# A change to a kernel

A Trainium2 kernel in Tile. Each change is traced through the code before it is run; then its result is given, and at the end why.

## The inputs

From the reference program:

~~~python
D_MODEL = 2048
BATCH = 1
SEQ = 256
DEPTH = 1
CHUNK = 64
Q_BLOCK = 128
MIX_WIDTH = D_MODEL
DIFF_HEADS = 4
DIFF_QK_DIM = 128
DIFF_V_DIM = 2 * DIFF_QK_DIM
DIFF_WIDTH = DIFF_HEADS * DIFF_V_DIM
GMLP_CHUNK = 128
GMLP_GROUPS = 8
GMLP_GROUP_DIM = 128
GMLP_WIDTH = GMLP_GROUPS * GMLP_GROUP_DIM
IN_DIM = 3 * DIFF_HEADS * 2 * DIFF_QK_DIM // 2 * 2 // 2 * 1 + 0
IN_DIM = 2 * (DIFF_HEADS * 2 * DIFF_QK_DIM) + DIFF_WIDTH + 2 * GMLP_WIDTH
NUM_BUCKETS = 32
MAX_DISTANCE = 128
FFN_HIDDEN = ((8 * D_MODEL // 3 + 255) // 256) * 256
PLE_DIM = 256
EPS = 1e-6
NEG_INF = -1e30
N_META = 16
POOL_WIDTH = D_MODEL
POOL_WINDOWS = (2, 4, 8, 16)
N_POOL_GROUPS = len(POOL_WINDOWS)
POOL_GROUP = POOL_WIDTH // N_POOL_GROUPS
CONV_WIDTH = D_MODEL
CONV_K = 3
N_BRANCHES = 2
FFN_HIDDEN_2 = ((8 * D_MODEL // 3 + 255) // 256) * 256
IN_PROJ_WIDTH = POOL_WIDTH + 3 * CONV_WIDTH + N_BRANCHES * D_MODEL
_drawn_inputs = setup_inputs
def setup_inputs(seed=0):
    out = dict(first_inputs(seed))
    for name, value in second_inputs(seed + 1).items():
        if name != "x":
            out[name + "_2"] = value
    return out
def setup_inputs(seed=0):
    import zlib
    import numpy as np
    out = dict(_drawn_inputs(seed))
    spreads = {}
    factors = {'lambda_k1': 2.957,
     'lambda_q2': 2.884,
     'gmlp_ln_b': 7.168,
     'norm_mix_g_2': 2.977,
     'b_gate_2': 8.0,
     'pool_scale_2': 30.933,
     'norm_ffn_g_2': 14.984,
     'norm_final_g_2': 7.719}
    for name, (base, spread) in spreads.items():
        noise = np.random.default_rng([zlib.crc32(name.encode()), seed]).standard_normal(out[name].shape)
        drawn = base * np.exp(spread * noise) if base else spread * noise
        out[name] = __import__('jax').numpy.asarray(drawn.astype(out[name].dtype))
    for name, factor in factors.items():
        out[name] = (out[name] * factor).astype(out[name].dtype)
    return out
~~~

## The kernel

This version passes the check below.

~~~python
import contextlib
import math
import numpy as np
import concourse.bass as bass
import concourse.tile as tile
from concourse import mybir
F32 = mybir.dt.float32
F32R = mybir.dt.float32r
I32 = mybir.dt.int32
AF = mybir.ActivationFunctionType
ALU = mybir.AluOpType
AX = mybir.AxisListType
P = 128
T = 256
D = 2048
KD = D // P
META = 16
TM = META + T
H = 4
HID = 5632
BLOCKS = (16, 16, 12)
EPS = 1e-6
NEG = -1e30
STEP = 1024
CHUNK = 2048
AHEAD = 3
RAW_BUFS = 4
COLS = {}
_n = 0
for _name, _w in (
    ("attn_g", 16), ("ffn_g", 16), ("fin_g", 16), ("mix_g2", 16), ("ffn_g2", 16),
    ("pool_s", 16), ("b_gate", 32), ("conv", 48), ("fin_g2", 16), ("subln", 2), ("lam", 4),
    ("ln_g", 8), ("ln_b", 8),
):
    COLS[_name] = (_n, _n + _w)
    _n += _w
NCOLS = _n
def plan():
    units = []
    def a(kind, w, c0, kt, k0=0, nc=256, **kw):
        units.append(dict(kind=kind, w=w, c0=c0, kt=kt, k0=k0, nc=nc, **kw))
    for j in range(2):
        a("v", "w_in", 2048 + 512 * j, 16, nc=512, j=j)
    for j in range(2):
        a("zg", "w_in", 4096 + 512 * j, 16, nc=512, j=j)
    for h in range(H):
        a("q", "w_in", 256 * h, 16, h=h)
        a("k", "w_in", 1024 + 256 * h, 16, h=h)
    for p in range(4):
        a("zu", "w_in", 3072 + 256 * p, 16, p=p)
    for p in range(8):
        a("out", "w_out", 256 * p, 16, p=p)
    t0 = 0
    for b, n in enumerate(BLOCKS):
        for p in range(n // 2):
            c = t0 * P + 256 * p
            a("w1", "ffn_w1", c, 16, p=p)
            a("w3", "ffn_w3", c, 16, p=p)
        for p in range(8):
            a("w2", "ffn_w2", 256 * p, n, k0=t0 * P, p=p, last=b == len(BLOCKS) - 1)
        t0 += n
    for p in range(8):
        a("up", "pl_w_up", 256 * p, 2, p=p)
        a("gate", "pl_w_gate", 256 * p, 16, p=p)
    for g in range(4):
        for q in range(2):
            a("u2", "w_in_2", 512 * g + 256 * q, 16, g=g, p=2 * g + q)
        for q in range(2):
            a("ga2", "w_in_2", 8192 + 512 * g + 256 * q, 16, p=2 * g + q)
        for q in range(2):
            a("pool2", "pool_w_2", 256 * q, 4, k0=512 * g, g=g, p=2 * g + q)
    for p in range(8):
        a("gc2", "w_in_2", 4096 + 256 * p, 16, p=p)
        a("v2", "w_in_2", 6144 + 256 * p, 16, p=p)
        a("gb2", "w_in_2", 2048 + 256 * p, 16, p=p)
    for p in range(8):
        a("gbr2", "w_in_2", 10240 + 256 * p, 16, p=p)
    for p in range(8):
        a("conv2", "conv_out_w_2", 256 * p, 16, p=p)
    for p in range(8):
        a("o2", "w_o_2", 256 * p, 16, p=p)
    t0 = 0
    for b, n in enumerate(BLOCKS):
        for p in range(n // 2):
            c = t0 * P + 256 * p
            a("w1b", "w_gate_up_2", c, 16, p=p)
            a("w3b", "w_gate_up_2", HID + c, 16, p=p)
        for p in range(8):
            a("w2b", "w_down_2", 256 * p, n, k0=t0 * P, p=p, last=b == len(BLOCKS) - 1)
        t0 += n
    steps = []
    for u in units:
        per = min(STEP // u["nc"], u["kt"])
        u["steps"] = u["kt"] // per
        for i in range(u["steps"]):
            steps.append(dict(u=u, i=i, kt=i * per, nk=per, size=per * u["nc"]))
    chunks = []
    for n, s in enumerate(steps):
        if n < 2 or not chunks or chunks[-1]["size"] + s["size"] > CHUNK or n == 2:
            off = chunks[-1]["off"] + P * chunks[-1]["size"] if chunks else 0
            chunks.append(dict(off=off, size=0))
        s["chunk"], s["at"] = len(chunks) - 1, chunks[-1]["size"]
        chunks[-1]["size"] += s["size"]
    return units, steps, chunks
def t5_buckets():
    rel = np.arange(-255, 128)
    n = np.abs(rel)
    edges = [8, 12, 16, 23, 32, 46, 64, 91]
    large = np.zeros_like(n) + 7
    for e in edges:
        large += n >= e
    return np.where(rel > 0, 16, 0) + np.where(n < 8, n, np.minimum(large, 15))
class Kernel:
    def __init__(self, tc, a, out):
        self.tc, self.nc, self.a, self.out = tc, tc.nc, a, out
        self.units, self.steps, self.chunks = plan()
    def col(self, name, i, n=1):
        o = COLS[name][0] + i
        return self.cols[:, o:o + n]
    def tmp(self, shape, tag, bufs=2, dt=F32):
        return self.tp.tile(shape, dt, tag=tag, name=tag, bufs=bufs)
    def misc(self):
        return self.pm.tile([P, 512], F32, tag="misc", name="misc", bufs=2)
    def rsqrt(self, m, out):
        v = self.nc.vector
        t = self.tmp([P, META], "ct", 1)[:, :m.shape[1]]
        v.tensor_scalar(t.bitcast(I32), m.bitcast(I32), 1, None, ALU.logical_shift_right)
        v.tensor_scalar(out.bitcast(I32), t.bitcast(I32), -1, 0x5F3759DF, ALU.mult, ALU.add)
        for _ in range(3):
            v.tensor_tensor(t, out, out, ALU.mult)
            v.scalar_tensor_tensor(t, t, -0.5, m, ALU.mult, ALU.mult)
            v.scalar_tensor_tensor(out, t, 1.5, out, ALU.add, ALU.mult)
    def few(self, name, n=2):
        return self.tmp([P, META], name, 2)[:, :n]
    def sums(self, parts):
        m = self.misc()
        for tt in range(2):
            for i, (x, w) in enumerate(parts):
                self.nc.tensor.matmul(m[:, 2 * tt:2 * tt + 2], x[:, tt * P:(tt + 1) * P], self.sel[:, w],
                                      start=i == 0, stop=i == len(parts) - 1)
        return m[:, 0:4].rearrange("p (t s) -> p s t", s=2)
    def root(self, m, scale):
        a, r = self.few("ca"), self.few("cr")
        self.nc.vector.tensor_scalar(a, m, scale, EPS, ALU.mult, ALU.add)
        self.rsqrt(a, r)
        return r
    def diagonal(self, r):
        d = self.tmp([P, 2, P], "dg", 2)
        for tt in range(2):
            self.nc.vector.tensor_scalar(d[:, tt], self.ident, r[:, tt:tt + 1], None, ALU.mult)
        return d
    def spread(self, d):
        m = self.misc()
        self.nc.tensor.matmul(m[:, :T].rearrange("p (a b) -> p a b", b=P), self.ones, d, start=True, stop=True)
        return m[:, :T]
    def norm_at(self, n, parts, scale, dst):
        w = {}
        def first():
            w["m"] = self.sums(parts())
        def second():
            w["r"] = self.root(w["m"][:, 0], scale)
            w["d"] = self.diagonal(w["r"])
        def third():
            self.nc.scalar.activation(dst, self.spread(w["d"]), AF.Copy)
        for i, fn in enumerate((first, second, third)):
            self.later(n + i, fn)
        return w
    def both(self, x, w=0):
        return [(x[:, 0], w), (x[:, 1], w)]
    def square_last(self):
        sq = self.tmp([P, 2, T], "sq")
        self.nc.scalar.activation(sq, self.h[7], AF.Square)
        return sq
    def bc(self, ap, n):
        return ap.unsqueeze(1).to_broadcast([P, n, ap.shape[-1]])
    def split(self, hi, lo, src):
        self.nc.scalar.activation(hi, src, AF.Copy)
        self.nc.vector.tensor_tensor(lo, src, hi.bitcast(F32), ALU.subtract)
    def split_scaled(self, hi, lo, src, g):
        self.nc.scalar.activation(hi, src, AF.Identity, scale=g)
        self.nc.vector.scalar_tensor_tensor(lo, src, g, hi.bitcast(F32), ALU.mult, ALU.subtract)
    def xs_mv(self, kt):
        return self.xs[kt // 2][:, kt % 2]
    def gs_mv(self, kt, a=META):
        return self.gs[kt // 2][:, kt % 2, :, a:]
    def gs_x(self, p):
        return self.gs[p][:, :, :, META:]
    def split_pair(self, d, src):
        self.split(d[:, :, 0], d[:, :, 1], src)
    def load(self, c):
        ch = self.chunks[c]
        t = self.wp.tile([P, CHUNK], F32, tag="raw", name="raw", bufs=RAW_BUFS)
        n = ch["size"]
        src = self.a["w"][ch["off"]:ch["off"] + P * n].rearrange("(p l) -> p l", l=n)
        self.nc.sync.dma_start(t[:, :n], src)
        self.raw[c] = t
    def split_step(self, n):
        s = self.steps[n]
        src = self.raw[s["chunk"]][:, s["at"]:s["at"] + s["size"]]
        hi = self.wp.tile([P, STEP], F32R, tag="hi", name="hi", bufs=AHEAD + 1)[:, :s["size"]]
        lo = self.wp.tile([P, STEP], F32R, tag="lo", name="lo", bufs=AHEAD + 1)[:, :s["size"]]
        self.split(hi, lo, src)
        s["hi"] = hi.rearrange("p (k c) -> p k c", c=s["u"]["nc"])
        s["lo"] = lo.rearrange("p (k c) -> p k c", c=s["u"]["nc"])
    def acc(self):
        return self.pa.tile([P, 2, 512], F32, tag="acc", name="acc", bufs=3)
    def mm(self, n):
        s = self.steps[n]
        u = s["u"]
        if s["i"] == 0:
            u["ps"] = self.acc()
        if u is self.units[-1]:
            u.setdefault("all", []).append(s)
            return
        ps, hi, lo = u["ps"], s["hi"], s["lo"]
        kind = u["kind"]
        matmul = self.nc.tensor.matmul
        for j in range(s["nk"]):
            kt = s["kt"] + j
            first, last = kt == 0, kt == u["kt"] - 1
            if kind in ("v", "zg"):
                for tt in range(2):
                    x = self.xs_mv(kt)
                    xh, xl = (x[:, i, tt * P:(tt + 1) * P] for i in range(2))
                    matmul(ps[:, tt, :], xh, hi[:, j, :], start=first, stop=False)
                    matmul(ps[:, tt, :], xh, lo[:, j, :], start=False, stop=False)
                    matmul(ps[:, tt, :], xl, hi[:, j, :], start=False, stop=last)
                continue
            for m in range(2):
                self.mm_one(u, s, j, m)
    def mm_one(self, u, s, j, m):
        kind, ps, hi, lo = u["kind"], u["ps"], s["hi"], s["lo"]
        matmul = self.nc.tensor.matmul
        kt = s["kt"] + j
        first, last = kt == 0, kt == u["kt"] - 1
        wh = hi[:, j, m * P:(m + 1) * P]
        wl = lo[:, j, m * P:(m + 1) * P]
        if kind in ("u2", "gc2", "v2"):
            a = 0 if kind == "u2" else META - 2
            x = self.gs_mv(kt, a)
            o = ps[:, m, 0:TM - a]
            matmul(o, wh, x[:, 0, :], start=first, stop=False)
            matmul(o, wh, x[:, 1, :], start=False, stop=False)
            matmul(o, wl, x[:, 0, :], start=False, stop=last)
            return
        x = self.src[kind](u, kt)
        matmul(ps[:, m, :], wh, x, start=first, stop=False)
        matmul(ps[:, m, T:], wl, x[:, 0, :], start=False, stop=last)
    def whole(self, ps, out):
        b = self.tmp([P, 2, T], "half")
        self.nc.scalar.activation(b, ps[:, :, T:], AF.Copy)
        self.nc.vector.tensor_tensor(out, ps[:, :, :T], b, ALU.add)
    def whole_r(self, ps, out, r):
        self.whole(ps, out)
        self.nc.vector.tensor_tensor(out, out, self.bc(r, 2), ALU.mult)
    def add_residual(self, ps, p):
        h = self.h[p]
        self.nc.vector.tensor_tensor(h, ps[:, :, :T], h, ALU.add)
        self.nc.vector.tensor_tensor(h, ps[:, :, T:], h, ALU.add)
    def squares(self, p, acc):
        h = self.h[p]
        if p == 0:
            self.nc.gpsimd.tensor_tensor(acc, h, h, ALU.mult)
        else:
            sq = self.tmp([P, 2, T], "sq")
            self.nc.gpsimd.tensor_tensor(sq, h, h, ALU.mult)
            self.nc.gpsimd.tensor_tensor(acc, acc, sq, ALU.add)
    def at(self, n, fn):
        self.hooks.setdefault(n, []).append(fn)
    def run(self):
        tc, nc = self.tc, self.nc
        with contextlib.ExitStack() as ctx:
            pool = lambda name, **kw: ctx.enter_context(tc.tile_pool(name=name, bufs=1, **kw))
            self.wp, self.cp, self.tp = pool("weights"), pool("const"), pool("temps")
            self.pa = pool("pacc", space=bass.MemoryType.PSUM)
            self.pm = pool("pmisc", space=bass.MemoryType.PSUM)
            ctx.enter_context(tc.manual_schedule())
            self.raw, self.hooks = {}, {}
            self.src = {}
            xs = lambda u, kt: self.xs_mv(kt)
            gs = lambda u, kt: self.gs_mv(kt)
            for k in ("q", "k", "zu", "w1", "w3", "gate", "conv2", "w1b", "w3b"):
                self.src[k] = xs
            for k in ("out", "w2", "ga2", "gb2", "gbr2", "o2", "w2b"):
                self.src[k] = gs
            self.src["up"] = lambda u, kt: self.pt[:, kt]
            self.src["pool2"] = lambda u, kt: self.xs_mv(4 * u["g"] + kt)
            self.block1 = tc.tile_pool(name="block1", bufs=1)
            self.b1 = self.block1.__enter__()
            self.prologue()
            loaded = 0
            n_steps = len(self.steps)
            for n in range(-AHEAD, n_steps):
                ahead = n + AHEAD
                if ahead < n_steps:
                    while loaded < len(self.chunks) and loaded < self.steps[ahead]["chunk"] + RAW_BUFS:
                        for fn in self.hooks.pop(("load", loaded), []):
                            fn()
                        self.load(loaded)
                        loaded += 1
                    for fn in self.hooks.pop(("split", ahead), []):
                        fn()
                    self.split_step(ahead)
                if n < 0:
                    continue
                self.n = n
                self.mm(n)
                for fn in self.hooks.pop(("mm", n), []):
                    fn()
                s = self.steps[n]
                if s["i"] == s["u"]["steps"] - 1:
                    getattr(self, "ev_" + s["u"]["kind"])(s["u"])
                for fn in self.hooks.pop(n, []):
                    fn()
            assert not self.hooks, list(self.hooks)
            self.block2.__exit__(None, None, None)
    def later(self, steps, fn):
        if steps:
            self.at(self.n + steps, fn)
        else:
            fn()
    def prologue(self):
        nc, a = self.nc, self.a
        cp, b1 = self.cp, self.b1
        self.cols = cp.tile([P, NCOLS], F32, name="cols")
        self.ones = cp.tile([P, P], F32, name="ones")
        self.xs = [cp.tile([P, 2, 2, T], F32R, name=f"xs{i}") for i in range(8)]
        self.gs = [cp.tile([P, 2, 2, TM], F32R, name=f"gs{i}") for i in range(8)]
        hs = [cp.tile([P, 4, T], F32, name=f"h{i}") for i in range(4)]
        self.h = [hs[i // 2][:, 2 * (i % 2):2 * (i % 2) + 2] for i in range(8)]
        self.r = cp.tile([P, TM], F32, name="r")
        self.r1 = cp.tile([P, T], F32, name="r1")
        self.acc1 = cp.tile([P, 2, T], F32, name="acc1")
        self.acc2 = cp.tile([P, 2, T], F32, name="acc2")
        self.gg = cp.tile([P, KD], F32, name="gg")
        self.gf2 = cp.tile([P, KD], F32, name="gf2")
        self.rtok = cp.tile([P, 2], F32, name="rtok")
        self.ident = cp.tile([P, P], F32, name="ident")
        self.sel = cp.tile([P, 4, 2], F32, name="sel")
        self.v = b1.tile([P, 2, 1024], F32, name="v")
        self.vn = b1.tile([P, 2, 1024], F32, name="vn")
        self.bias = b1.tile([P, H, T], F32, name="bias")
        self.wst = b1.tile([P, 8, P], F32, name="wst")
        self.bsb = b1.tile([P, 8, P], F32, name="bsb")
        self.rwb = b1.tile([P, 8, P], F32, name="rwb")
        self.subg = b1.tile([P, 2], F32, name="subg")
        self.nlam = b1.tile([P, 1], F32, name="nlam")
        nc.vector.memset(self.ones, 1.0)
        nc.vector.memset(self.sel, 1.0)
        nc.vector.memset(self.sel[:, 0, 1:2], 0.0)
        nc.vector.memset(self.sel[:, 1, 0:1], 0.0)
        nc.scalar.dma_start(self.cols, a["cols"])
        nc.scalar.activation(self.nlam, self.ones[:, 0:1], AF.Copy)
        x = a["x"].rearrange("p (k t) -> p k t", t=T)
        def load_x(p):
            nc.sync.dma_start(self.h[p], x[:, 2 * p:2 * p + 2])
        def prep_x(p):
            self.split_h(self.xs[p], p, self.col("attn_g", 2 * p, 2))
            self.squares(p, self.acc1)
        for p in range(8):
            self.at(("load", (p + 2) // 2 if p > 1 else p), lambda p=p: load_x(p))
            self.at(("split", p), lambda p=p: prep_x(p))
        def norm_x():
            w = self.norm_at(0, lambda: self.both(self.acc1), 1.0 / D, self.r[:, META:])
            self.later(1, lambda: nc.vector.tensor_copy(self.rtok, w["r"]))
        self.at(7, lambda: self.later(1, norm_x))
        def consts1():
            nc.scalar.dma_start(self.wst, a["wst"].rearrange("p (g i) -> p g i", i=P))
            nc.scalar.dma_start(self.bsb, a["bs"].partition_broadcast(P).rearrange("p (g i) -> p g i", i=P))
        self.at(2, lambda: nc.scalar.dma_start(self.ident, a["cst"][:, 0:P]))
        self.at(8, consts1)
        self.at(12, self.consts2)
        self.at(15, self.lam)
        self.at(16, self.bias1)
        self.at(20, self.gate_rows)
        self.at(24, self.meta)
    def consts2(self):
        nc, a = self.nc, self.a
        b1 = self.b1
        self.jm = b1.tile([P, P], F32, name="jm")
        self.oh = b1.tile([P, 384], F32, tag="at", name="oh")[:32]
        self.rb = b1.tile([32, H], F32, name="rb")
        mt = b1.tile([P, 2, T], F32, tag="o", name="mt")
        self.mt, self.msq = (mt[:, i].rearrange("p (k t) -> p k t", t=META) for i in range(2))
        nc.scalar.dma_start(self.rb, a["rel"])
        nc.scalar.dma_start(self.oh, a["onehot"])
        nc.scalar.dma_start(self.jm, a["cst"][:, P:2 * P])
        nc.scalar.dma_start(self.mt, a["meta"].rearrange("p (k t) -> p k t", t=META))
    def lam(self):
        nc, b1 = self.nc, self.b1
        pr = b1.tile([P, 2], F32, name="lam")
        nc.vector.tensor_tensor(pr, self.col("lam", 0, 2), self.col("lam", 2, 2), ALU.mult)
        m = self.misc()
        nc.tensor.matmul(m[:, 0:2], self.ones, pr, start=True, stop=True)
        e = b1.tile([P, 2], F32, name="lame")
        nc.scalar.activation(e, m[:, 0:2], AF.Exp)
        init = 0.8 - 0.6 * math.exp(-0.0)
        nc.vector.scalar_tensor_tensor(self.nlam, e[:, 1:2], init, e[:, 0:1], ALU.subtract, ALU.subtract)
        nc.vector.tensor_scalar(self.subg, self.col("subln", 0, 2), 1.0 - init, None, ALU.mult)
        nc.vector.tensor_tensor(self.gg, self.col("fin_g", 0, KD), self.col("mix_g2", 0, KD), ALU.mult)
        nc.vector.tensor_tensor(self.gf2, self.col("fin_g", 0, KD), self.col("fin_g", 0, KD), ALU.mult)
        nc.vector.tensor_copy(self.sel[:, 2:4, 1], self.gf2[:, KD - 2:])
    def bias1(self):
        nc = self.nc
        m = self.misc()
        nc.tensor.matmul(m[:H, :384], self.rb, self.oh, start=True, stop=True)
        t = self.b1.tile([P, 384], F32, tag="att", name="tb")[:H]
        nc.scalar.activation(t, m[:H, :384], AF.Copy)
        d = self.a["scratch"]
        nc.scalar.dma_start(d, t)
        mh = self.b1.tile([P, H, T], F32, tag="qk", name="mh")
        src = bass.AP(tensor=d.tensor, offset=d.offset, ap=[[1, P], [384, H], [1, T]])
        nc.scalar.dma_start(mh, src)
        def rest():
            for i in range(2):
                m = self.misc()
                mv = m.rearrange("p (h k) -> p h k", k=T)
                nc.tensor.matmul(mv, self.jm, mh[:, 2 * i:2 * i + 2], start=True, stop=True)
                nc.scalar.activation(self.bias[:, 2 * i:2 * i + 2], mv, AF.Copy)
            nc.vector.memset(self.bias[0:64, :, 192:T], NEG)
        self.later(4, rest)
    def gate_rows(self):
        self.nc.vector.memset(self.wst[64:P, :, 0:64], 0.0)
        for i in range(2):
            m = self.misc()
            mv = m.rearrange("p (g i) -> p g i", i=P)
            self.nc.tensor.matmul(mv, self.ones, self.wst[:, 4 * i:4 * i + 4], start=True, stop=True)
            for g in range(4 * i, 4 * i + 4):
                self.nc.vector.scalar_tensor_tensor(self.rwb[:, g], mv[:, g - 4 * i], self.col("ln_b", g), self.bsb[:, g],
                                                    ALU.mult, ALU.add)
    def meta(self):
        nc = self.nc
        mt, sq = self.mt, self.msq
        nc.gpsimd.tensor_tensor(sq, mt, mt, ALU.mult)
        s = self.b1.tile([P, META], F32, name="ms")
        nc.vector.tensor_reduce(s, sq.rearrange("p k t -> p t k"), AX.X, ALU.add)
        m = self.misc()
        nc.tensor.matmul(m[:, :META], self.ones, s, start=True, stop=True)
        a = self.few("ca", META)
        nc.vector.tensor_scalar(a, m[:, :META], 1.0 / D, EPS, ALU.mult, ALU.add)
        self.rsqrt(a, self.r[:, :META])
        g = self.col("mix_g2", 0, KD)
        nc.vector.tensor_tensor(sq, mt, g.unsqueeze(2).to_broadcast([P, KD, META]), ALU.mult)
        for i in range(8):
            d = self.gs[i][:, :, :, :META]
            s = sq[:, 2 * i:2 * i + 2]
            nc.gpsimd.tensor_copy(d[:, :, 0], s)
            nc.gpsimd.tensor_tensor(d[:, :, 1], s, d[:, :, 0].bitcast(F32), ALU.subtract)
    def ev_v(self, u):
        def out():
            for tt in range(2):
                self.nc.scalar.activation(self.v[:, tt, 512 * u["j"]:512 * u["j"] + 512], u["ps"][:, tt], AF.Copy,
                                          scale=self.rtok[:, tt:tt + 1])
        if u["j"] == 0:
            self.later(3, out)
        else:
            out()
    def ev_zg(self, u):
        nc, j = self.nc, u["j"]
        if j == 0:
            self.st = [self.b1.tile([P, 2, 6], F32, name=f"st{tt}") for tt in range(2)]
        for tt in range(2):
            g = self.vn[:, tt, 512 * j:512 * j + 512]
            nc.scalar.activation(g, u["ps"][:, tt], AF.Gelu_apprx_tanh, scale=self.rtok[:, tt:tt + 1])
            nc.vector.bn_stats(self.st[tt][:, j], g)
        if j == 0:
            return
        mv = self.b1.tile([P, 2, 2], F32, name="mv")
        for tt in range(2):
            nc.vector.bn_aggr(mv[:, tt], self.st[tt].rearrange("p a b -> p (a b)"))
        r = self.root(mv[:, :, 1], 1.0)
        for tt in range(2):
            t = self.vn[:, tt]
            nc.vector.tensor_scalar(t, t, mv[:, tt, 0:1], r[:, tt:tt + 1], ALU.subtract, ALU.mult)
    def whole_pool(self, ps, out):
        self.whole(ps, out)
        self.nc.gpsimd.tensor_tensor(out, out, self.bc(self.r[:, META:], 2), ALU.mult)
    def ev_q(self, u):
        self.qk = self.b1.tile([P, 4, T], F32, tag="qk", name="qk")
        self.whole_pool(u["ps"], self.qk[:, 0:2])
    def ev_k(self, u):
        qk, h = self.qk, u["h"]
        self.whole_pool(u["ps"], qk[:, 2:4])
        self.attention(qk, h)
    def attention(self, qk, h):
        nc = self.nc
        v, s, t = nc.vector, nc.scalar, nc.tensor
        b1 = self.b1
        q, k = qk[:, 0:2], qk[:, 2:4]
        parts = ((0, P), (P, 384))
        w = {}
        def scores():
            s0 = self.misc()[:, :2 * P].rearrange("p (m k) -> p m k", k=P)
            s1 = self.misc().rearrange("p (m k) -> p m k", k=T)
            for m in range(2):
                t.matmul(s0[:, m], q[:, m, :P], k[:, m, :P], start=True, stop=True)
            for m in range(2):
                t.matmul(s1[:, m], q[:, m, P:], k[:, m], start=True, stop=True)
            w["s"] = s0, s1
        def softmax():
            lg = w["lg"] = b1.tile([P, 2, 384], F32, tag="lg", name="lg")
            mx, sm = (b1.tile([P, 4], F32, tag=g, name=g) for g in ("mx", "sm"))
            w["sm"] = sm
            b = self.bias[:, h]
            for i, (a, e) in enumerate(parts):
                v.scalar_tensor_tensor(lg[:, :, a:e], w["s"][i], P ** -0.5, self.bc(b[:, P:] if i == 0 else b, 2),
                                       ALU.mult, ALU.add)
                v.tensor_reduce(mx[:, 2 * i:2 * i + 2], lg[:, :, a:e], AX.X, ALU.max)
            v.tensor_scalar(mx, mx, -1.0, None, ALU.mult)
            for i, (a, e) in enumerate(parts):
                for m in range(2):
                    c = slice(2 * i + m, 2 * i + m + 1)
                    s.activation(lg[:, m, a:e], lg[:, m, a:e], AF.Exp, bias=mx[:, c], accum_out=sm[:, c])
        def mix():
            lg, sm = w["lg"], w["sm"]
            v.reciprocal(sm, sm)
            at = w["at"] = b1.tile([P, 384], F32, tag="at", name="at")
            for i, (a, e) in enumerate(parts):
                s0, s1 = (sm[:, 2 * i + m:2 * i + m + 1] for m in range(2))
                v.tensor_scalar(s1, s1, self.nlam, None, ALU.mult)
                v.tensor_scalar(at[:, a:e], lg[:, 0, a:e], s0, None, ALU.mult)
                v.scalar_tensor_tensor(at[:, a:e], lg[:, 1, a:e], s1, at[:, a:e], ALU.mult, ALU.add)
        def turn():
            m = w["t"] = self.misc()
            for i in range(3):
                t.transpose(m[:, i * P:(i + 1) * P], w["at"][:, i * P:(i + 1) * P], self.ident)
        def turned():
            w["att"] = b1.tile([P, 384], F32, tag="att", name="att")
            s.activation(w["att"], w["t"][:, :384], AF.Copy)
        def values():
            m = w["v"] = self.misc().rearrange("p (e t) -> p e t", t=T)
            for e in range(2):
                c = slice(256 * h + P * e, 256 * h + P * (e + 1))
                t.matmul(m[:, e], self.v[:, 0, c], w["att"][:, :T], start=True, stop=False)
                t.matmul(m[:, e, P:], self.v[:, 1, c], w["att"][:, T:], start=False, stop=True)
        def squares():
            w["o"] = b1.tile([P, 2, T], F32, tag="o", name="o")
            w["sq"] = self.tmp([P, 2, T], "sq")
            s.activation(w["sq"], w["v"], AF.Square)
            for e in range(2):
                s.activation(w["o"][:, e], w["v"][:, e], AF.Identity, scale=self.subg[:, e:e + 1])
            w["r"] = b1.tile([P, T], F32, tag="ro", name="ro")
            self.norm_at(2, lambda: self.both(w["sq"]), 0.5 / P, w["r"])
        def scale():
            nc.gpsimd.tensor_tensor(w["o"], w["o"], self.bc(w["r"], 2), ALU.mult)
        def part():
            self.split_pair(self.gs_x(h), w["o"])
        for n, fn in ((2, scores), (3, softmax), (4, mix), (6, turn), (7, turned), (8, values), (9, squares),
                      (14, scale), (16, part)):
            self.later(n, fn)
    def ev_zu(self, u):
        nc, p = self.nc, u["p"]
        v = nc.vector
        m = self.misc().rearrange("p (g t) -> p g t", t=T)
        for g in range(2):
            for tt in range(2):
                gg = 2 * p + g
                nc.tensor.matmul(m[:, g, tt * P:(tt + 1) * P], self.vn[:, tt, gg * P:(gg + 1) * P], self.wst[:, gg],
                                 start=True, stop=True)
        z = self.tmp([P, 2, T], "e1")
        self.whole_r(u["ps"], z, self.r[:, META:])
        nc.scalar.activation(z, z, AF.Gelu_apprx_tanh)
        def gate():
            st = self.tmp([P, 2, T], "e2")
            for g in range(2):
                gg = 2 * p + g
                v.scalar_tensor_tensor(st[:, g].rearrange("p (n i) -> p n i", i=P),
                                       m[:, g].rearrange("p (n i) -> p n i", i=P), self.col("ln_g", gg),
                                       self.bc(self.rwb[:, gg], 2), ALU.mult, ALU.add)
            v.tensor_tensor(z, z, st, ALU.mult)
            self.split_pair(self.gs_x(4 + p), z)
        self.later(1, gate)
    def ev_out(self, u):
        p = u["p"]
        self.opened(u, "ffn_g")
        if p == 7:
            self.block1.__exit__(None, None, None)
            self.block2 = self.tc.tile_pool(name="block2", bufs=1)
            self.b2 = self.block2.__enter__()
            self.pt = self.b2.tile([P, 2, 2, T], F32R, name="pt")
            self.ga = self.b2.tile([P, KD, T], F32, name="ga")
            self.gb = self.b2.tile([P, KD, T], F32, name="gb")
            self.later(20, self.load_p)
    def opened(self, u, g):
        p = u["p"]
        self.add_residual(u["ps"], p)
        if p == 7:
            sq = self.square_last()
            self.norm_at(1, lambda: self.both(self.acc1) + self.both(sq), 1.0 / D, self.r1)
        else:
            self.squares(p, self.acc1)
        self.split_h(self.xs[p], p, self.col(g, 2 * p, 2))
    def split_h(self, d, p, g):
        for k in range(2):
            self.split_scaled(d[:, k, 0], d[:, k, 1], self.h[p][:, k], g[:, k:k + 1])
    def load_p(self):
        pf = self.b2.tile([P, 2, TM], F32, tag="u", name="pf", bufs=2)[:, :, :T]
        self.nc.scalar.dma_start(pf, self.a["p"].rearrange("p (k t) -> p k t", t=T))
        self.later(8, lambda: self.split_pair(self.pt, pf))
    def ev_w1(self, u):
        t = self.tmp([P, 2, T], "e1")
        self.whole_r(u["ps"], t, self.r1)
        self.sl = self.tmp([P, 2, T], "e2")
        self.nc.scalar.activation(self.sl, t, AF.Silu)
    def ev_w3(self, u):
        nc, sl = self.nc, self.sl
        nc.gpsimd.tensor_tensor(sl, sl, self.bc(self.r1, 2), ALU.mult)
        t = self.tmp([P, 2, T], "e1")
        self.whole(u["ps"], t)
        nc.vector.tensor_tensor(t, t, sl, ALU.mult)
        self.split_pair(self.gs_x(u["p"]), t)
    def ev_w2(self, u):
        p = u["p"]
        self.add_residual(u["ps"], p)
        if u["last"]:
            self.split_pair(self.xs[p], self.h[p])
    def ev_up(self, u):
        self.upt = self.b2.tile([P, 2, TM], F32, tag=f"w{u['p'] % 2}", name="up")[:, :, :T]
        self.whole(u["ps"], self.upt)
    def ev_gate(self, u):
        nc, p = self.nc, u["p"]
        h = self.h[p]
        t = self.tmp([P, 2, T], "e1")
        self.whole(u["ps"], t)
        nc.scalar.activation(t, t, AF.Sigmoid)
        nc.vector.tensor_tensor(t, t, self.upt, ALU.mult)
        nc.vector.tensor_tensor(h, h, t, ALU.add)
        if p == 7:
            self.norms2(self.square_last())
        self.split_h(self.gs_x(p), p, self.gg[:, 2 * p:2 * p + 2])
        if p == 7:
            return
        sq = self.acc1 if p == 0 else self.tmp([P, 2, T], "sq")
        nc.gpsimd.tensor_tensor(sq, h, h, ALU.mult)
        if p:
            nc.gpsimd.tensor_tensor(self.acc1, self.acc1, sq, ALU.add)
        def weigh():
            for k in range(2):
                c = self.gf2[:, 2 * p + k:2 * p + k + 1]
                if p == 0:
                    nc.vector.tensor_scalar(self.acc2[:, k], sq[:, k], c, None, ALU.mult)
                else:
                    nc.vector.scalar_tensor_tensor(self.acc2[:, k], sq[:, k], c, self.acc2[:, k], ALU.mult, ALU.add)
        if p:
            self.later(2, weigh)
        else:
            weigh()
    def norms2(self, sq):
        v, w = self.nc.vector, {}
        def first():
            w["m"] = self.sums(self.both(self.acc1, 0) + self.both(self.acc2, 1) + [(sq[:, 0], 2), (sq[:, 1], 3)])
        def second():
            a, r = self.few("ca", 4), self.few("cr", 4)
            v.tensor_scalar(a[:, 0:2], w["m"][:, 0], 1.0 / D, EPS, ALU.mult, ALU.add)
            v.tensor_scalar(a[:, 2:4], a[:, 0:2], EPS, None, ALU.mult)
            v.scalar_tensor_tensor(a[:, 2:4], w["m"][:, 1], 1.0 / D, a[:, 2:4], ALU.mult, ALU.add)
            self.rsqrt(a, r)
            w["d"] = [self.diagonal(r[:, 2 * i:2 * i + 2]) for i in (1, 0)]
        def third():
            for d, r in zip(w["d"], (self.r[:, META:], self.r1)):
                self.nc.scalar.activation(r, self.spread(d), AF.Copy)
        for i, fn in enumerate((first, second, third)):
            self.later(2 + i, fn)
        def residual(p):
            for k in range(2):
                h = self.h[p][:, k]
                v.scalar_tensor_tensor(h, h, self.col("fin_g", 2 * p + k), self.r1, ALU.mult, ALU.mult)
        for p in range(8):
            self.later(6 + 3 * p, lambda p=p: residual(p))
    def ev_u2(self, u):
        self.later(2 if u["p"] == 0 else 0, lambda: self.pool_sums(u))
    def pool_sums(self, u):
        nc, p, g = self.nc, u["p"], u["g"]
        s = self.b2.tile([P, 2, TM], F32, tag="u", name="u", bufs=2)
        nc.vector.tensor_tensor(s, u["ps"][:, :, :TM], self.bc(self.r, 2), ALU.mult)
        cur, lo = s, 0
        for i in range(g + 1):
            d = 1 << i
            lo += d
            new = self.b2.tile([P, 2, TM], F32, tag=f"w{i % 2}", name=f"w{i % 2}", bufs=1)
            a = META if i == g else lo
            nc.gpsimd.tensor_tensor(new[:, :, a:], cur[:, :, a:], cur[:, :, a - d:TM - d], ALU.add)
            cur = new
        def finish():
            t = self.tmp([P, 2, T], "e1")
            nc.vector.scalar_tensor_tensor(t, cur[:, :, META:], 1.0 / (1 << (g + 1)), s[:, :, META:],
                                           ALU.mult, ALU.subtract)
            self.split_pair(self.xs[p], t)
        self.later(3, finish)
    def gates(self, u, dst, c0):
        p = u["p"]
        t = self.tmp([P, 2, T], "e1")
        self.whole_r(u["ps"], t, self.r[:, META:])
        for k in range(2):
            self.nc.scalar.activation(dst[:, 2 * p + k], t[:, k], AF.Sigmoid, bias=self.col("b_gate", c0 + 2 * p + k))
    def ev_ga2(self, u):
        self.gates(u, self.ga, 0)
    def ev_gbr2(self, u):
        self.gates(u, self.gb, KD)
    def ev_pool2(self, u):
        p = u["p"]
        t = self.tmp([P, 2, T], "e1")
        self.whole(u["ps"], t)
        for k in range(2):
            g = self.ga[:, 2 * p + k]
            self.nc.vector.scalar_tensor_tensor(g, t[:, k], self.col("pool_s", 2 * p + k), g, ALU.mult, ALU.mult)
    def ev_gc2(self, u):
        self.gc = self.b2.tile([P, 2, TM], F32, tag="u", name="gc", bufs=2)[:, :, META - 2:]
        self.nc.vector.tensor_tensor(self.gc, u["ps"][:, :, :T + 2], self.bc(self.r[:, META - 2:], 2), ALU.mult)
    def ev_v2(self, u):
        nc, p, c = self.nc, u["p"], self.gc
        nc.gpsimd.tensor_tensor(c, c, self.bc(self.r[:, META - 2:], 2), ALU.mult)
        nc.vector.tensor_tensor(c, u["ps"][:, :, :T + 2], c, ALU.mult)
        y = self.y = self.tmp([P, 2, T], "e2")
        for k in range(2):
            w = [self.col("conv", 16 * i + 2 * p + k) for i in range(3)]
            nc.scalar.activation(y[:, k], c[:, k, 0:T], AF.Identity, scale=w[0])
            for i in (1, 2):
                nc.vector.scalar_tensor_tensor(y[:, k], c[:, k, i:i + T], w[i], y[:, k], ALU.mult, ALU.add)
        nc.gpsimd.tensor_tensor(y, y, self.bc(self.r[:, META:], 2), ALU.mult)
    def ev_gb2(self, u):
        t = self.tmp([P, 2, T], "e1")
        self.whole(u["ps"], t)
        self.nc.vector.tensor_tensor(t, t, self.y, ALU.mult)
        self.split_pair(self.xs[u["p"]], t)
    def ev_conv2(self, u):
        p, v = u["p"], self.nc.vector
        t = self.tmp([P, 2, T], "e1")
        self.whole(u["ps"], t)
        v.tensor_tensor(t, t, self.gb[:, 2 * p:2 * p + 2], ALU.mult)
        v.tensor_tensor(t, t, self.ga[:, 2 * p:2 * p + 2], ALU.add)
        self.split_pair(self.gs_x(p), t)
    def ev_o2(self, u):
        self.opened(u, "ffn_g2")
    ev_w1b, ev_w3b = ev_w1, ev_w3
    def ev_w2b(self, u):
        p = u["p"]
        if u is self.units[-1]:
            self.finish(u)
            return
        self.add_residual(u["ps"], p)
        if not u["last"]:
            return
        self.squares(p, self.acc1)
        if p < 7:
            self.later(2, lambda: self.scale_out(p))
    def finish(self, u):
        nc, p = self.nc, u["p"]
        h, ps = self.h[p], u["ps"]
        m = self.misc()[:, :T]
        m = [self.misc()[:, :2] for _ in range(2)]
        def total(x, **kw):
            for tt in range(2):
                nc.tensor.matmul(m[tt], x[:, tt * P:(tt + 1) * P], self.sel[:, 0], **kw)
        sq = []
        for k in range(2):
            for s in u["all"]:
                for j in range(s["nk"]):
                    self.mm_one(u, s, j, k)
            if k == 0:
                total(self.acc1[:, 0], start=True, stop=False)
                total(self.acc1[:, 1], start=False, stop=False)
            nc.vector.tensor_tensor(h[:, k], ps[:, k, :T], h[:, k], ALU.add)
            nc.vector.tensor_tensor(h[:, k], ps[:, k, T:], h[:, k], ALU.add)
            sq.append(self.tmp([P, 2, T], "sq")[:, 0])
            nc.scalar.activation(sq[k], h[:, k], AF.Square)
        for k in range(2):
            total(sq[k], start=False, stop=k == 1)
        a, r = self.few("ca"), self.few("cr")
        for tt in range(2):
            nc.vector.tensor_scalar(a[:, tt:tt + 1], m[tt][:, 0:1], 1.0 / D, EPS, ALU.mult, ALU.add)
        self.rsqrt(a, r)
        self.scale_out(p)
        m = self.spread(self.diagonal(r))
        out = self.out.rearrange("p (k t) -> p k t", t=T)
        for p in range(8):
            h = self.h[p]
            nc.vector.tensor_tensor(h, h, self.bc(m, 2), ALU.mult)
            (nc.sync if p % 2 else nc.scalar).dma_start(out[:, 2 * p:2 * p + 2], h)
    def scale_out(self, p):
        for k in range(2):
            h = self.h[p][:, k]
            self.nc.scalar.activation(h, h, AF.Identity, scale=self.col("fin_g2", 2 * p + k))
def feature_major(x):
    t, f = x.shape
    return np.ascontiguousarray(x.T.reshape(f // P, P, t).transpose(1, 0, 2)).reshape(P, -1)
def columns(*vectors):
    return np.concatenate([v.reshape(-1, P).T for v in vectors], axis=1)
def kernel(**inputs):
    import concourse.bacc as bacc
    from concourse.bass_utils import run_bass_kernel_spmd
    i = {n: np.asarray(v) for n, v in inputs.items()}
    flat = {n: i[n].reshape(-1, i[n].shape[-1]) for n in i}
    _, steps, _ = plan()
    chunks = {}
    for s in steps:
        u, k0 = s["u"], (s["u"]["k0"] + s["kt"] * P)
        w = flat[u["w"]][k0:k0 + s["nk"] * P, u["c0"]:u["c0"] + u["nc"]]
        w = w.reshape(s["nk"], P, u["nc"]).transpose(1, 0, 2).reshape(P, -1)
        chunks.setdefault(s["chunk"], []).append(w)
    w = np.concatenate([np.concatenate(chunks[c], axis=1).ravel() for c in sorted(chunks)])
    eye = np.eye(P, dtype=np.float32)
    onehot = np.zeros((32, 384), np.float32)
    buckets = t5_buckets()
    onehot[buckets, np.arange(len(buckets))] = 1.0
    arrays = {
        "w": w,
        "cols": columns(*(i[n] for n in (
            "attn_norm_g", "ffn_norm_g", "final_norm_g", "norm_mix_g_2", "norm_ffn_g_2", "pool_scale_2", "b_gate_2",
            "conv_w_2", "norm_final_g_2", "subln_g", "lambda_q1", "lambda_q2", "lambda_k1", "lambda_k2",
            "gmlp_ln_g", "gmlp_ln_b"))),
        "x": feature_major(i["x"][0]),
        "p": feature_major(i["p"][0, 0]),
        "meta": feature_major(i["meta_tokens_2"]),
        "wst": np.ascontiguousarray(i["gmlp_ws"][0].transpose(2, 0, 1)).reshape(P, -1),
        "bs": i["gmlp_b"].reshape(-1),
        "cst": np.concatenate([eye, eye[::-1]], axis=1),
        "onehot": onehot,
        "rel": i["rel_bias"],
    }
    nc = bacc.Bacc("TRN2", target_bir_lowering=False, num_devices=1, dynamic_dma_scratch_size=1024)
    args, feed = {}, {}
    for n, v in arrays.items():
        feed["in_" + n] = np.ascontiguousarray(v)
        args[n] = nc.dram_tensor("in_" + n, v.shape, mybir.dt.from_np(v.dtype), kind="ExternalInput").ap()
    out = nc.dram_tensor("out", (P, KD * T), F32, kind="ExternalOutput").ap()
    with tile.TileContext(nc) as tc:
        with tc.tile_pool(name="dram", bufs=1, space=bass.MemoryType.DRAM) as dp:
            args["scratch"] = dp.tile([H, 384], F32, name="scratch")
            Kernel(tc, args, out).run()
    r = run_bass_kernel_spmd(nc, [feed], core_ids=[0])
    o = r.results[0]["out"].reshape(P, KD, T).transpose(2, 1, 0)
    return np.ascontiguousarray(o).reshape(1, T, D)
~~~

## The check

Each version is built for the chip and then run in the instruction-level simulator with its race detector on. The run must end, and the outputs must be finite and agree with the reference within bounds. A version can fail by a data race, a semaphore race, a deadlock, NaN or inf, wrong values, a read of memory that it has not written, or a refusal by the build. The simulator fills memory that was never written with NaN and refuses most reads of bytes that still belong to an earlier tile. Tile gives a tile its slot at its first write; tiles of one tag take their slots in the order in which the code first writes them, while other ready work may be reordered; a deadlock over slots is found when the kernel is built.

## Change 1, to the kernel above

~~~diff
--- before.py
+++ after.py
@@ -153,7 +153,7 @@
         m = self.misc()
         self.nc.tensor.matmul(m[:, :T].rearrange("p (a b) -> p a b", b=P), self.ones, d, start=True, stop=True)
         return m[:, :T]
-    def norm_at(self, n, parts, scale, dst):
+    def norm_at(self, steps, parts, scale, dst):
         w = {}
         def first():
             w["m"] = self.sums(parts())
@@ -161,9 +161,11 @@
             w["r"] = self.root(w["m"][:, 0], scale)
             w["d"] = self.diagonal(w["r"])
         def third():
-            self.nc.scalar.activation(dst, self.spread(w["d"]), AF.Copy)
-        for i, fn in enumerate((first, second, third)):
-            self.later(n + i, fn)
+            w["s"] = self.spread(w["d"])
+        def fourth():
+            self.nc.scalar.activation(dst, w["s"], AF.Copy)
+        for n, fn in zip(steps, (first, second, third, fourth)):
+            self.later(n, fn, fn is second or (fn is fourth and n > steps[2]))
         return w
     def both(self, x, w=0):
         return [(x[:, 0], w), (x[:, 1], w)]
@@ -265,8 +267,9 @@
             sq = self.tmp([P, 2, T], "sq")
             self.nc.gpsimd.tensor_tensor(sq, h, h, ALU.mult)
             self.nc.gpsimd.tensor_tensor(acc, acc, sq, ALU.add)
-    def at(self, n, fn):
-        self.hooks.setdefault(n, []).append(fn)
+    def at(self, n, fn, first=False):
+        fns = self.hooks.setdefault(n, [])
+        fns.insert(0 if first else len(fns), fn)
     def run(self):
         tc, nc = self.tc, self.nc
         with contextlib.ExitStack() as ctx:
@@ -314,9 +317,9 @@
                     fn()
             assert not self.hooks, list(self.hooks)
             self.block2.__exit__(None, None, None)
-    def later(self, steps, fn):
+    def later(self, steps, fn, first=False):
         if steps:
-            self.at(self.n + steps, fn)
+            self.at(self.n + steps, fn, first)
         else:
             fn()
     def prologue(self):
@@ -361,7 +364,7 @@
             self.at(("load", (p + 2) // 2 if p > 1 else p), lambda p=p: load_x(p))
             self.at(("split", p), lambda p=p: prep_x(p))
         def norm_x():
-            w = self.norm_at(0, lambda: self.both(self.acc1), 1.0 / D, self.r[:, META:])
+            w = self.norm_at((0, 1, 2, 3), lambda: self.both(self.acc1), 1.0 / D, self.r[:, META:])
             self.later(1, lambda: nc.vector.tensor_copy(self.rtok, w["r"]))
         self.at(7, lambda: self.later(1, norm_x))
         def consts1():
@@ -380,7 +383,7 @@
         self.jm = b1.tile([P, P], F32, name="jm")
         self.oh = b1.tile([P, 384], F32, tag="at", name="oh")[:32]
         self.rb = b1.tile([32, H], F32, name="rb")
-        mt = b1.tile([P, 2, T], F32, tag="o", name="mt")
+        mt = b1.tile([P, 2, T], F32, tag="o", name="mt", bufs=2)
         self.mt, self.msq = (mt[:, i].rearrange("p (k t) -> p k t", t=META) for i in range(2))
         nc.scalar.dma_start(self.rb, a["rel"])
         nc.scalar.dma_start(self.oh, a["onehot"])
@@ -500,13 +503,15 @@
         def softmax():
             lg = w["lg"] = b1.tile([P, 2, 384], F32, tag="lg", name="lg")
             mx, sm = (b1.tile([P, 4], F32, tag=g, name=g) for g in ("mx", "sm"))
-            w["sm"] = sm
+            w["mx"], w["sm"] = mx, sm
             b = self.bias[:, h]
             for i, (a, e) in enumerate(parts):
                 v.scalar_tensor_tensor(lg[:, :, a:e], w["s"][i], P ** -0.5, self.bc(b[:, P:] if i == 0 else b, 2),
                                        ALU.mult, ALU.add)
                 v.tensor_reduce(mx[:, 2 * i:2 * i + 2], lg[:, :, a:e], AX.X, ALU.max)
             v.tensor_scalar(mx, mx, -1.0, None, ALU.mult)
+        def exps():
+            lg, mx, sm = w["lg"], w["mx"], w["sm"]
             for i, (a, e) in enumerate(parts):
                 for m in range(2):
                     c = slice(2 * i + m, 2 * i + m + 1)
@@ -534,20 +539,21 @@
                 t.matmul(m[:, e], self.v[:, 0, c], w["att"][:, :T], start=True, stop=False)
                 t.matmul(m[:, e, P:], self.v[:, 1, c], w["att"][:, T:], start=False, stop=True)
         def squares():
-            w["o"] = b1.tile([P, 2, T], F32, tag="o", name="o")
+            w["o"] = b1.tile([P, 2, T], F32, tag="o", name="o", bufs=2)
             w["sq"] = self.tmp([P, 2, T], "sq")
             s.activation(w["sq"], w["v"], AF.Square)
             for e in range(2):
                 s.activation(w["o"][:, e], w["v"][:, e], AF.Identity, scale=self.subg[:, e:e + 1])
             w["r"] = b1.tile([P, T], F32, tag="ro", name="ro")
-            self.norm_at(2, lambda: self.both(w["sq"]), 0.5 / P, w["r"])
+            self.norm_at((3, 5, 6, 7) if h < H - 1 else (2, 3, 4, 5), lambda: self.both(w["sq"]), 0.5 / P, w["r"])
         def scale():
             nc.gpsimd.tensor_tensor(w["o"], w["o"], self.bc(w["r"], 2), ALU.mult)
         def part():
             self.split_pair(self.gs_x(h), w["o"])
-        for n, fn in ((2, scores), (3, softmax), (4, mix), (6, turn), (7, turned), (8, values), (9, squares),
-                      (14, scale), (16, part)):
-            self.later(n, fn)
+        end = 2 if h < H - 1 else 0
+        for n, fn in ((2, scores), (3, softmax), (4, exps), (5, mix), (6, turn), (7, turned), (8, values),
+                      (9, squares), (14 + end, scale), (16 + end, part)):
+            self.later(n, fn, fn in (softmax, turned, squares))
     def ev_zu(self, u):
         nc, p = self.nc, u["p"]
         v = nc.vector
@@ -569,7 +575,7 @@
                                        self.bc(self.rwb[:, gg], 2), ALU.mult, ALU.add)
             v.tensor_tensor(z, z, st, ALU.mult)
             self.split_pair(self.gs_x(4 + p), z)
-        self.later(1, gate)
+        self.later(1, gate, True)
     def ev_out(self, u):
         p = u["p"]
         self.opened(u, "ffn_g")
@@ -586,7 +592,7 @@
         self.add_residual(u["ps"], p)
         if p == 7:
             sq = self.square_last()
-            self.norm_at(1, lambda: self.both(self.acc1) + self.both(sq), 1.0 / D, self.r1)
+            self.norm_at((1, 2, 3, 3), lambda: self.both(self.acc1) + self.both(sq), 1.0 / D, self.r1)
         else:
             self.squares(p, self.acc1)
         self.split_h(self.xs[p], p, self.col(g, 2 * p, 2))
~~~

### Trace

1. The hunks in order.
- `norm_at` takes four step offsets. The spread matmul (`third`, a "misc" PSUM tile) and the ACT copy into `dst` (`fourth`) become separate hooks; `second`, and `fourth` when later than `third`, go to the front of a step's list.
- `at` and `later` gain `first`.
- `norm_x` uses (0, 1, 2, 3).
- `mt` and `w["o"]` get bufs=2 on tag "o" (+2048 bytes per partition).
- `softmax` is cut; `exps` runs at +4, `mix` moves from +4 to +5.
- The head norm uses (3, 5, 6, 7), or (2, 3, 4, 5) for the last head; `scale` and `part` move to +16/+18, or +14/+16.
- `softmax`, `turned`, `squares` and zu's `gate` go to the front.
- `opened` uses (1, 2, 3, 3).

2. Names and callers. `norm_at` is called from `norm_x`, `squares` and `opened`, and all three pass tuples. `norms2` calls `self.later` with two arguments, which the default covers. `exps` reads `w["mx"]` and `w["sm"]`, set by `w["mx"], w["sm"] = mx, sm` one step earlier. Does a hook get added to a list already popped? A zero offset calls `fn()` directly and every other offset is at least 1, so no.

3. `norm_x`. Hook 7 adds it to step 8. `first` runs at 8, `second` is put in step 9, and the `rtok` copy is appended to step 9 afterwards, so `w["r"]` exists when it runs. `third` is at 10, `fourth` at 11. `ev_v` for j=0 runs at step 7 and its `out` at 10 reads `rtok`, written at 9. `self.r[:, META:]` is written at 11; its first reader is `ev_q` at step 35. Misc use is m at 8 to 9 and the spread at 10 to 11; `lam` takes its own at 15. This closes.

4. Step numbers. The v and zg units have nc=512, so 2 k-tiles a step and 8 steps each: 0 to 31. The q and k units have 4 steps each, so `ev_k` runs at B = 39, 47, 55, 63. The zu evictions fall at 67, 71, 75, 79, and out starts at 80.

5. One middle head, base B, next head at B+8. Misc tiles of this head: s0 and s1 at +2 (read +3), t at +6 (read +7), v at +8 (read +9), m at +12 (read +14), s at +15 (read +16). Of the next head: s0 and s1 at +10 (read +11), t at +14 (read +15), v at +16 (read +17).
- Is a third tile needed before a reader is issued? At +10 both slots are needed, and v was read at +9. At +12 both scores were read at +11.
- At +14, `second` is at the front and reads m before `turn` writes.
- At +15, `turned` reads t before `third` writes s.
- At +16, `fourth` was added at +9 at the front, so the order is `fourth`, `scale`, `values`. The copy of s precedes v, and `w["r"]` is written before `scale` reads it.
- At +18 the scores of the second-next head need both slots; s was read at +16 and v at +17. No wait points forward in program order.

6. The tail, B = 63, with head 2's norm overlapping zu. Head 2's hooks land at `first` 67, `second` 69, `third` 70, `fourth` and `scale` 71, `part` 73.
- 65: s0, s1; 66: `softmax` reads both.
- 67: `ev_zu` takes z0, then `exps`, then `first` takes m. Two live.
- 68: `gate` reads z0.
- 69: `second` reads m, then `turn` takes t.
- 70: `turned` reads t, then `third` takes s.
- 71: `ev_zu` takes z1 before the hooks. Is the pool then full with s and z1 when `values` wants a tile? Yes, but the hook list is `fourth`, `scale`, `values`: the ACT copy that frees s is issued ahead of the values matmul. It waits for PE's spread from 70 and otherwise only for work written before it. No cycle.
- 72: `gate` was inserted ahead of `squares`; z1 and v are both read.
- 74: m. 75: `ev_zu` takes z2, then `second` reads m. 76: `gate` reads z2, then `third` takes s. 77: `fourth`, then `scale`. 79: z3 and `part`. 80: `gate` reads z3.
Never more than two live tiles without an earlier-issued reader, even if slots strictly alternate.

7. Tag "o". o of head h is written at +9 and last read by `part` at +18; the next head's o is written at +17. One slot would make the ACT write at +17 wait for a later `part`, a cycle. Do the two slots cover it? The third o comes at +25, after +18. `mt` holds a slot until `meta` at step 24, and o of head 0 starts at 48. Closed; every "o" request says bufs=2.

8. Other single-slot tags. "lg": +3 to +5, next at +11. "mx" and "sm": same span. "at": +5 to +6. "att": +7 to +8. "ro": the slot is taken at its first write, `fourth` at +16, and read at `scale`; the next write is +24, or +22 for the last head (77 against 71 for head 2). "qk": `ev_q` of the next head writes at +4 and `scores` read at +2. "sq" with two slots: written +9, read by `first` at +12, next write +17. "dg", "ca" and "cr" stay within one or two steps and have two slots. Closed.

9. Consumers of `gs`. `out` begins at 80 with kt 0 to 3, gs[0] and gs[1]. gs[2] is written at 73 and gs[3] at 79, before kt 4 to 7 at 81. gs[7] comes from `gate` at 80; kt 12 to 15 are read at 83. `xs` and the zu path are untouched.

10. `opened`, p=7. At +3, `third` is appended and `fourth` after it; `n > steps[2]` is false for 3 and 3, so `w["s"]` exists. `self.r1` is ready before `ev_w1` four steps on. The sq tile is read at +1 and other sq writes come much later.

11. Legality. `fourth` is the former `activation(..., AF.Copy)` on a PSUM source. GpSimd gets no PSUM operand: `scale` reads `w["o"]` and `w["r"]`, both SBUF, as the Trainium skill's PSUM page requires. The misc and acc banks remain 2 + 6 = 8.

12. Space in bytes per partition. Weights: 32768 + 16384 + 16384 = 65536. Const: xs 32768, gs 34816, h 16384, rest about 8288, so 92256. Temps: 16384 + 2048 + 320 = 18752. Block1: v and vn 16384, the four 4096-byte tiles 16384, qk 4096, o 4096, lg 3072, at and att 3072, ro 1024, jm 512, small ones about 448: 49088. Total 225632. The Trainium skill's SBUF page gives 224 KiB active, 229376; less the 1024 set by `dynamic_dma_scratch_size`, 228352 remains. Its usual 16 KiB reserve cannot apply, since the earlier total of 223584 already exceeds 208 KiB. Margin about 2.7 KiB. block2, about 45600, is smaller than block1.

13. Weighing. No fault was followed to a failure. The riskiest new access is the values matmul at step 71, with both misc slots taken; it closes on `fn is fourth and n > steps[2]`, which puts the freeing copy ahead. Second is the tag "o" overlap, closed by bufs=2, then the narrow space margin. The forecast is a pass.

Verdict before the run: it passes the check (chance of passing: 92 in 100).

### Result

The version passed the check.

## Why change 1 passed

A near version deadlocked:

~~~text
DeadlockException: Deadlock detected!
Tile o_1568 (needed by I-1571, InstActivation from kernel.py::546) is waiting for a slot of tag 'o' (without tag= or offset=, a tile's tag is its name) of pool 'block1' (bufs=1); all of that tag's slots are held by o_1319.
Tile raw_1632 (needed by I-1633, InstDMACopy from kernel.py::197) is waiting for a slot of tag 'raw' (without tag= or offset=, a tile's tag is its name) of pool 'weights' (bufs=4); all of that tag's slots are held by raw_1381, raw_1446, raw_1514, raw_1574.
[cut]
~~~

From that version to this one:

~~~diff
--- before.py
+++ after.py
@@ -384,5 +384,5 @@
         self.oh = b1.tile([P, 384], F32, tag="at", name="oh")[:32]
         self.rb = b1.tile([32, H], F32, name="rb")
-        mt = b1.tile([P, 2, T], F32, tag="o", name="mt")
+        mt = b1.tile([P, 2, T], F32, tag="o", name="mt", bufs=2)
         self.mt, self.msq = (mt[:, i].rearrange("p (k t) -> p k t", t=META) for i in range(2))
         nc.scalar.dma_start(self.rb, a["rel"])
@@ -540,5 +540,5 @@
                 t.matmul(m[:, e, P:], self.v[:, 1, c], w["att"][:, T:], start=False, stop=True)
         def squares():
-            w["o"] = b1.tile([P, 2, T], F32, tag="o", name="o")
+            w["o"] = b1.tile([P, 2, T], F32, tag="o", name="o", bufs=2)
             w["sq"] = self.tmp([P, 2, T], "sq")
             s.activation(w["sq"], w["v"], AF.Square)
~~~

The place closest to breaking is the slot of `w["o"]`. For heads 0 to 2 the change moves `part` from +16 to +18, while the next head's `squares`, eight steps later, first writes its own "o" at +17. Before the change one slot was enough: `part` at +16 came before the write at +17.

What keeps it right is `w["o"] = b1.tile([P, 2, T], F32, tag="o", name="o", bufs=2)`, with the same `bufs=2` on `mt`, which shares the tag. The third "o" comes at +25, after `part` of the first at +18; for the last head's "o" at 72 the older one, head 1's, is done at 65.

The near version differs only in those two lines. Its message says that `o_1568`, needed by an `InstActivation`, waits for the only slot, held by `o_1319`. Likely these are the "o" tiles of consecutive heads: the ACT write of the new one waits for a release that needs the older head's `part`, whose ACT copy is written later. The `raw` wait is likely a consequence of that stall.

The deciding rule comes from the check's text and the message, with each engine's order kept as written by `tc.manual_schedule()`: tiles of one tag take slots in first-write order, and a cycle over slots is found at build. The Trainium skill's PSUM page adds that ScalarE's queue is strict FIFO.

On a chip. No chip run of this version is shown, and a pass in the simulator leaves that open.

The trace in hindsight. Step 7 decided it: it names the one-slot cycle at +17 against `part` at +18, which fits the one-slot wait on "o" in the near version's message (the message names no step or head), and closes it on `bufs=2`. No step's conclusion is found false; only step 9's remark that the zu path is untouched is loose, since zu's `gate` keeps its step but moves to the front of that step's list, as steps 1 and 6 say.

The recount agrees: evictions at 39, 47, 55, 63; head 2's hooks at 67, 69, 70, 71, 73; last head's at 74 to 77, then 79; `out` from 80; 225632 bytes in all.

Step 12 rests on a guess: that `dynamic_dma_scratch_size=1024` takes 1024 bytes per partition. The pass settles that the tiles fit, not the size of the margin. It also settles for the build the two-slot "misc" order at step 71. A run with `fourth` behind `values` is not run.

To carry over. When a change delays the last read of a tile in a pipelined loop, compare that step with the next trip's first write of the same tag. If `tc.manual_schedule()` holds ACT to the written order, the write now comes first in it and the late read also runs on ACT, one slot makes a cycle: the tag needs a second, or the read has to go back ahead of the write.
